# A change to a kernel

A Trainium2 kernel in raw Bass. Each change is traced through the code before it is run; then its result is given, and at the end why.

## The inputs

From the reference program:

~~~python
D_MODEL = 1024
BATCH = 1
SEQ = 256
DEPTH = 1
DEC_BATCH = 1
DEC_SEQ = 2048
PAST_LEN = 128
N_ATTN_HEADS = 4
QK_DIM = 64
V_DIM = 2 * QK_DIM
ATTN_WIDTH = N_ATTN_HEADS * V_DIM
QK_WIDTH = N_ATTN_HEADS * 2 * QK_DIM
N_FOURIER_GROUPS = 4
FOURIER_GROUP_DIM = 128
FOURIER_WIDTH = N_FOURIER_GROUPS * FOURIER_GROUP_DIM
MIX_WIDTH = ATTN_WIDTH + FOURIER_WIDTH
IN_WIDTH = 2 * QK_WIDTH + ATTN_WIDTH + FOURIER_WIDTH
D_FF = -(-8 * D_MODEL // (3 * 256)) * 256
ROPE_THETA = 10000.0
Q_BLOCK = 128
LN_EPS = 1e-5
ALPHA = (2 * DEPTH) ** 0.25
BETA = (8 * DEPTH) ** -0.25
N_MOD = 6
kernel_name = 'hymba_fnet_diffattn_deepnorm_encoder'
_drawn_inputs = setup_inputs
def setup_inputs(seed: int = 0) -> dict:
    key = jax.random.key(seed)
    ks = jax.random.split(key, 24)
    nrm = lambda k, shape, s: jax.random.normal(k, shape, jnp.float32) * s
    w_in = nrm(ks[4], (DEPTH, D_MODEL, IN_WIDTH), D_MODEL ** -0.5)
    v_scale = jnp.concatenate([jnp.ones((2 * QK_WIDTH,), jnp.float32),
                               jnp.full((ATTN_WIDTH,), BETA, jnp.float32),
                               jnp.ones((FOURIER_WIDTH,), jnp.float32)])
    w_in = w_in * v_scale
    return {
        'x_prompt': nrm(ks[0], (BATCH, SEQ, D_MODEL), 1.0),
        'x_sample': nrm(ks[1], (DEC_BATCH, DEC_SEQ, D_MODEL), 1.0),
        'c_prompt': nrm(ks[2], (BATCH, D_MODEL), 1.0),
        'c_sample': nrm(ks[3], (DEC_BATCH, D_MODEL), 1.0),
        'w_ada': nrm(ks[5], (DEPTH, D_MODEL, N_MOD * D_MODEL), 0.1 * D_MODEL ** -0.5),
        'b_ada': nrm(ks[6], (DEPTH, N_MOD * D_MODEL), 0.01),
        'w_in': w_in,
        'lambda_q1': nrm(ks[7], (DEPTH, QK_DIM), 0.1),
        'lambda_k1': nrm(ks[8], (DEPTH, QK_DIM), 0.1),
        'lambda_q2': nrm(ks[9], (DEPTH, QK_DIM), 0.1),
        'lambda_k2': nrm(ks[10], (DEPTH, QK_DIM), 0.1),
        'subln_g': 1.0 + nrm(ks[11], (DEPTH, V_DIM), 0.02),
        'w_fourier': nrm(ks[12], (DEPTH, N_FOURIER_GROUPS, FOURIER_GROUP_DIM, FOURIER_GROUP_DIM), FOURIER_GROUP_DIM ** -0.5),
        'w_out': nrm(ks[13], (DEPTH, MIX_WIDTH, D_MODEL), BETA * MIX_WIDTH ** -0.5),
        'ln1_g': 1.0 + nrm(ks[14], (DEPTH, D_MODEL), 0.02),
        'ln1_b': nrm(ks[15], (DEPTH, D_MODEL), 0.02),
        'w_gate': nrm(ks[16], (DEPTH, D_MODEL, D_FF), BETA * D_MODEL ** -0.5),
        'w_up': nrm(ks[17], (DEPTH, D_MODEL, D_FF), BETA * D_MODEL ** -0.5),
        'w_down': nrm(ks[18], (DEPTH, D_FF, D_MODEL), BETA * D_FF ** -0.5),
        'ln2_g': 1.0 + nrm(ks[19], (DEPTH, D_MODEL), 0.02),
        'ln2_b': nrm(ks[20], (DEPTH, D_MODEL), 0.02),
    }
def setup_inputs(seed=0):
    import zlib
    import numpy as np
    out = dict(_drawn_inputs(seed))
    spreads = {}
    factors = {'lambda_q1': 31.712,
     'lambda_k1': 49.64,
     'lambda_q2': 24.467,
     'lambda_k2': 38.392,
     'subln_g': 61.69,
     'ln1_g': 23.651,
     'ln1_b': 23.459,
     'ln2_g': 23.545,
     'ln2_b': 24.214,
     'w_gate': 4.852,
     'w_up': 4.733,
     'w_down': 4.731}
    for name, (base, spread) in spreads.items():
        noise = np.random.default_rng([zlib.crc32(name.encode()), seed]).standard_normal(out[name].shape)
        drawn = base * np.exp(spread * noise) if base else spread * noise
        out[name] = __import__('jax').numpy.asarray(drawn.astype(out[name].dtype))
    for name, factor in factors.items():
        out[name] = (out[name] * factor).astype(out[name].dtype)
    return out
~~~

## The kernel

This version passes the check below. Parts that the changes do not touch are left out, as marked.

~~~python
from contextlib import ExitStack
import concourse.bass as bass
from concourse import mybir
F32 = mybir.dt.float32
F32R = mybir.dt.float32r
ALU = mybir.AluOpType
ACT = mybir.ActivationFunctionType
AX_X = mybir.AxisListType.X
P = 128
D = 1024
KD = D // P
PROMPT, SAMPLE = 256, 2048
PT, ST = PROMPT // P, SAMPLE // P
NT = PT + ST
HEADS, QK, MAPS = 4, 64, 2
# ... lines 16 to 31 left out
    def sb(self, name, shape, dt=F32):
        return self.ctx.enter_context(self.nc.sbuf_tensor(f"{self.tag}_{name}", shape, dt))
# ... lines 34 to 42 left out
class Chain:
# ... lines 44 to 47 left out
    def wait(self):
        self.eng.drain()
# ... lines 50 to 68 left out
def modulation(nc, keep, cT, w_ada, b_ada, mod_rows, lam_in):
    with ExitStack() as ctx:
# ... lines 71 to 115 left out
        def _(pe):
# ... lines 117 to 128 left out
            nc.tensor.matmul(lamb[:, 0:1], keep["ones"][0:1, :], lam_s[:, 5:6], start=True, stop=True).then_inc(lamb_done, 1)
# ... lines 130 to 135 left out
        def _(dve):
            chain = Chain(dve)
            nc.vector.memset(keep["ones"][:], 1.0).then_inc(kept, 1)
# ... lines 139 to 161 left out
            nc.vector.tensor_scalar(keep["subln_g"][:], keep["subln"][:], 1.0 - LAMBDA_INIT, None, ALU.mult)
# ... lines 163 to 167 left out
def project(nc, keep, x, w_in, rope, q_d, k_d, v_d, u_d):
    with ExitStack() as ctx:
# ... lines 170 to 246 left out
        def _(act):
            def split_h(t, slot):
# ... lines 249 to 251 left out
                nc.scalar.activation(h_hi[:, slot, :, :], h_raw[:], ACT.Copy).then_inc(hhi_done, 1)
            def copy_qk(t):
# ... lines 254 to 256 left out
                nc.scalar.activation(qk_cols[:], qk_tp[:], ACT.Copy).then_inc(qk_copied, 1)
            split_h(0, 0)
            for k in range(KD):
                act.wait_ge(w_landed[k % 2], 16 * (k // 2 + 1))
                nc.scalar.activation(w_hi[:, k, :], w_raw[:, k % 2, :], ACT.Copy).then_inc(w_hi_done, 1)
            def body(t, slot):
# ... lines 263 to 267 left out
                for c in (2, 3):
                    act.wait_ge(chunk_done[c], t + 1)
                    nc.scalar.activation(out[:, 0, c * 512:(c + 1) * 512], acc[:, c, :], ACT.Copy).then_inc(vu_out, 1)
# ... lines 271 to 344 left out
        def _(dve):
# ... lines 346 to 375 left out
                nc.vector.tensor_tensor(w_lo[:, k, :], w_raw[:, k % 2, :], w_hi[:, k, :].bitcast(F32),
                                        ALU.subtract).then_inc(w_lo_done, 1)
            def body(t, slot, loads):
                if not last(t):
                    counts[1 - slot] = 16 * loads
                    norm(t + 1, 1 - slot)
                    modulate(t + 1, 1 - slot)
                if at(t, 1):
                    dve.wait_ge(qk_out, 2 * t)
                half = QK // 2
                for c in (0, 1):
                    dve.wait_ge(chunk_done[c], t + 1)
                    if c == 0:
                        dve.wait_ge(rot_landed[slot], 16 * ((t - slot) // 2 + 1) if isinstance(t, int) else rot_value[slot])
                    src = acc[:, c, :].rearrange("p (m d) -> p m d", d=QK)
                    direct = turned[:, c, 0, :].rearrange("p (m d) -> p m d", d=QK)
                    cross = turned[:, c, 1, :].rearrange("p (m d) -> p m d", d=QK)
                    def table(which, a, b):
                        return rot[:, slot, which, a:b].unsqueeze(1).to_broadcast([P, 8, b - a])
                    nc.vector.tensor_tensor(direct, src, table(0, 0, QK), ALU.mult)
                    nc.vector.tensor_tensor(cross[:, :, 0:half], src[:, :, half:QK], table(1, 0, half), ALU.mult)
                    nc.vector.tensor_tensor(cross[:, :, half:QK], src[:, :, 0:half], table(1, half, QK),
                                            ALU.mult).then_inc(turned_done, 1)
            rot_value = {}
            body(0, 0, 1)
            body(1, 1, 2)
            pass
            with dve.Fori(0, (NT - 4) // 2) as j:
                pass
                rot_value[0], rot_value[1] = 16 * j + 32, 16 * j + 32
                body(2 + 2 * j, 0, j + 2)
                body(3 + 2 * j, 1, j + 3)
                pass
            pass
            body(NT - 2, 0, NT // 2)
            body(NT - 1, 1, 0)
class Step:
    def __init__(self, quad, c, head, n=None):
        self.quad, self.c, self.head, self.n = quad, c, head, n
        self.N = 4 * quad + c
        self.half = 2 * quad + c // 2
        self.known = isinstance(self.N, int)
        self.odd = c % 2
    def at(self, least):
        return not self.known or self.N >= least
    def back(self, by):
        m = self.c - by
        return Step(self.quad + m // 4, m % 4, self.head)
def head_steps(eng, step):
    for n in range(8):
        step(Step(n // 4, n % 4, 0, n))
    with eng.Fori(0, 2) as j:
        for c in range(4):
            step(Step(2 + j, c, 0))
    with eng.Fori(1, HEADS) as head:
        for n in range(4):
            step(Step(4 * head, n, head, n))
        with eng.Fori(0, 3) as j:
            for c in range(4):
                step(Step(4 * head + 1 + j, c, head))
    total = HEADS * ST
    for n in range(5):
        step(Step((total + n) // 4, n % 4, HEADS - 1, ST + n))
def attention_sample(nc, keep, q_d, k_d, v_d, att_d):
    with ExitStack() as ctx:
        s = Scope(nc, ctx, "att")
        LAST = HEADS * ST
        ITEMS_W = 4
        HALF = ST // 2 * P
        k_raw = s.sb("k_raw", [P, MAPS, ST * P])
        v_raw = s.sb("v_raw", [P, ST, P])
        k_t = s.sb("k_t", [P, MAPS, ST * P], F32R)
        v_hi = s.sb("v_hi", [P, ST, P], F32R)
        v_lo = s.sb("v_lo", [P, ST, P], F32R)
        q_raw = s.sb("q_raw", [P, 2, MAPS, 2 * P])
        q_t = s.sb("q_t", [P, 2, 2, MAPS, 2 * P], F32R)
        e = s.sb("e", [P, 4, MAPS, ST * P])
        w_hi = s.sb("w_hi", [P, 2, ST, 2 * P], F32R)
        w_lo = s.sb("w_lo", [P, 2, ST, 2 * P], F32R)
        peak = s.sb("peak", [P, MAPS, 4])
# ... lines 456 to 462 stand in the diff
        halves = s.sb("halves", [P, 2])
        f_out = s.sb("f_out", [P, 2 * P])
        sc = s.ps("sc", [P, ST * P])
        ring = s.ps("ring", [P, 2, 4, P])
        o = s.ps("o", [P, 2, 512])
        k_landed, v_landed = s.sem("k_landed"), s.sem("v_landed")
        q_landed = [s.sem("q_landed0"), s.sem("q_landed1")]
        khi_done, klo_done, vhi_done, vlo_done = (s.sem(x) for x in ("khi_done", "klo_done", "vhi_done", "vlo_done"))
        qhi_done, qsplit_done = s.sem("qhi_done"), s.sem("qsplit_done")
        ring_full, ring_read, whi_done = s.sem("ring_full"), s.sem("ring_read"), s.sem("whi_done")
        s_done, peak_done, exp_done = s.sem("s_done"), s.sem("peak_done"), s.sem("exp_done")
        w_done, pv_done = s.sem("w_done"), s.sem("pv_done")
        z_done, z2_done, x_done, var_done = s.sem("z_done"), s.sem("z2_done"), s.sem("x_done"), s.sem("var_done")
        pow_done, diag_done, fb_done, f_done = s.sem("pow_done"), s.sem("diag_done"), s.sem("fb_done"), s.sem("f_done")
        ready = s.sem("ready")
        ratio_done, w2_done = s.sem("ratio_done"), s.sem("w2_done")
        stored = s.sem("stored")
        def items(st):
            return ITEMS_W * (st.N - 2)
        def turning(st):
            return st.at(2) and not (st.known and st.N > LAST + 1)
        def weighing(st):
            return st.at(1) and not (st.known and st.N > LAST)
        block = ctx.enter_context(nc.Block())
        @block.sync
        def _(sp):
            def load_q(m, index, slot):
                if not isinstance(m, int) or m >= 2:
                    sp.wait_ge(qsplit_done, m - 1)
                for half in range(2):
                    sp.dma_start(q_raw[half * QK:(half + 1) * QK, slot, :, :],
                                 q_d.rearrange("p (m c) q -> p c m q", m=MAPS)[index]).then_inc(q_landed[slot], 16)
            def load_kv(head):
                if not isinstance(head, int):
                    sp.wait_ge(klo_done, 4 * head)
                for mp in range(MAPS):
                    for half in range(2):
                        src = k_d.rearrange("(h g) (m c) q -> h m c g q", h=HEADS, m=MAPS)[head][mp][:, 1:]
                        sp.dma_start(k_raw[half * QK:(half + 1) * QK, mp, :].rearrange("c (g q) -> c g q", q=2 * P),
                                     src).then_inc(k_landed, 16)
                if not isinstance(head, int):
                    sp.wait_ge(vlo_done, 2 * head)
                for half in range(2):
                    kts = slice(half * ST // 2, (half + 1) * ST // 2)
                    sp.dma_start(v_raw[:, kts, :],
                                 v_d[:LAST].rearrange("(h t) p d -> h p t d", t=ST)[head][:, kts]).then_inc(v_landed, 16)
            load_q(0, 1, 0)
            load_kv(0)
            load_q(1, 2, 1)
            with sp.Fori(1, HEADS) as head:
                load_q(8 * head - 6, 9 * head - 6, 0)
                load_q(8 * head - 5, 9 * head - 5, 1)
                load_kv(head)
                with sp.Fori(0, 2) as j:
                    load_q(8 * head - 4 + 2 * j, 9 * head - 4 + 2 * j, 0)
                    load_q(8 * head - 3 + 2 * j, 9 * head - 3 + 2 * j, 1)
                load_q(8 * head, 9 * head + 1, 0)
                load_q(8 * head + 1, 9 * head + 2, 1)
            with sp.Fori(0, 3) as j:
                load_q(LAST // 2 - 6 + 2 * j, LAST // 2 - 2 + 2 * j, 0)
                load_q(LAST // 2 - 5 + 2 * j, LAST // 2 - 1 + 2 * j, 1)
            for i in range(2):
                load_q(LAST // 2 + i, LAST // 2 + 2 + i, i)
        @block.tensor
        def _(pe):
            def turn(r, slot, blocks):
                if not isinstance(r, int) or r >= 2:
                    pe.wait_ge(ring_read, r - 1)
                for i, b in enumerate(blocks):
                    m = nc.tensor.transpose(ring[:, slot, i, :], b, keep["ident"][:])
                m.then_inc(ring_full, 1)
            def scores(st, mp):
                for h in range(2):
                    x = 4 * st.N + 2 * mp + h
                    if not st.known or x >= 2:
                        pe.wait_ge(exp_done, x - 1)
                    if st.n == 0:
                        pe.wait_ge(klo_done, 4 * st.head + 2 * mp + h + 1)
                    for c in (2 * h, 2 * h + 1):
                        cols = slice(c * 512, (c + 1) * 512)
                        tokens = slice(st.odd * P, st.odd * P + P)
                        nc.tensor.matmul(sc[:, cols], q_t[:, st.c // 2, 0, mp, tokens], k_t[:, mp, cols], start=True, stop=False)
                        m = nc.tensor.matmul(sc[:, cols], q_t[:, st.c // 2, 1, mp, tokens], k_t[:, mp, cols],
                                             start=False, stop=True)
                    m.then_inc(s_done, 1)
            def weighted(st, part):
                p_slot = (st.c - 3) // 2 % 2
                quarter = part + (0 if st.odd else 2)
                for kt in range(quarter * 4, quarter * 4 + 4):
                    dst = o[:, p_slot, 0:2 * P]
                    nc.tensor.matmul(dst, v_hi[:, kt, :], w_hi[:, p_slot, kt, :], start=(kt == 0), stop=False)
                    nc.tensor.matmul(dst, v_lo[:, kt, :], w_hi[:, p_slot, kt, :], start=False, stop=False)
                    m = nc.tensor.matmul(dst, v_hi[:, kt, :], w_lo[:, p_slot, kt, :], start=False, stop=(kt == ST - 1))
                if part == 1:
                    m.then_inc(pv_done, 1)
            def turn_w(st, item):
                for i in range(2):
                    first = 4 * (item + i)
                    turn(items(st) + item + i, i,
                         [e[:, (st.c - 2) % 4, 0, kt * P:(kt + 1) * P] for kt in range(first, first + 4)])
            def step(st):
                live = not st.known or st.N < LAST
                if live:
                    if not st.odd:
                        pe.wait_ge(qsplit_done, st.half + 1)
                    scores(st, 0)
                if st.odd and 5 <= (st.N if st.known else 5):
                    p = st.half - 2
                    pe.wait_ge(z2_done, p + 1)
                    for i in range(2):
                        m = nc.tensor.matmul(o[:, (st.c - 5) // 2 % 2, 2 * P + i:2 * P + i + 1], z2[:, i * P:(i + 1) * P],
                                             keep["ones"][:, 0:1], start=True, stop=True)
                    m.then_inc(x_done, 1)
                if not st.odd and 6 <= (st.N if st.known else 6):
                    p = st.half - 3
                    pe.wait_ge(diag_done, p + 1)
                    nc.tensor.matmul(o[:, (st.c - 6) // 2 % 2, 2 * P:4 * P], keep["ones"][:],
                                     diag[:].rearrange("p i q -> p (i q)"), start=True, stop=True).then_inc(fb_done, 1)
                if turning(st):
                    pe.wait_ge(w_done, st.N - 1)
                    turn_w(st, 0)
                pv = st.at(3) and not (st.known and st.N > LAST + 2)
                if pv:
                    if st.odd:
                        p = st.half - 1
                        if not st.known or p >= 2:
                            pe.wait_ge(f_done, p - 1)
                    if st.n == 3:
                        pe.wait_ge(vlo_done, 2 * st.head + 1)
                    if st.c == 0 and st.n in (None, 4):
                        pe.wait_ge(vlo_done, 2 * st.head + 2)
                    if not st.odd:
                        pe.wait_ge(ring_read, items(st))
                        weighted(st, 0)
                if live:
                    scores(st, 1)
                if turning(st):
                    pe.wait_ge(w2_done, st.N - 1)
                    turn_w(st, 2)
                if pv:
                    if st.odd:
                        pe.wait_ge(ring_read, items(st) + 2)
                        weighted(st, 0)
                    weighted(st, 1)
            head_steps(pe, step)
        @block.scalar
        def _(act):
            def split_q(slot, landed):
                act.wait_ge(q_landed[slot], landed)
                for form in range(2):
                    m = nc.scalar.activation(q_t[:, slot, form, :, :], q_raw[:, slot, :, :], ACT.Copy)
                m.then_inc(qhi_done, 1)
            def split_w(st, item):
                t = st.back(2)
                for i in range(item, item + 2):
                    act.wait_ge(ring_full, items(st) + i + 1)
                    if i == 0 and st.at(6):
                        act.wait_ge(pv_done, 2 * (t.half - 2) + 2)
                    nc.scalar.activation(w_hi[:, t.c // 2, 4 * i:4 * i + 4, t.c % 2 * P:t.c % 2 * P + P],
                                         ring[:, i % 2, :, :], ACT.Copy).then_inc(whi_done, 1)
            split_q(0, 32)
            split_q(1, 32)
            def step(st):
                live = not st.known or st.N < LAST
                if st.n == 0 and live:
                    act.wait_ge(k_landed, 64 * (st.head + 1))
                    if st.at(1):
                        act.wait_ge(s_done, 4 * st.N)
                    for i in range(4):
                        cols = slice(i % 2 * HALF, (i % 2 + 1) * HALF)
                        nc.scalar.activation(k_t[:, i // 2, cols], k_raw[:, i // 2, cols], ACT.Copy).then_inc(khi_done, 1)
                for mp in range(MAPS):
                    if turning(st):
                        split_w(st, 2 * mp)
                    if not live:
                        continue
                    act.wait_ge(peak_done, 2 * st.N + mp + 1)
                    for h in range(2):
                        cols = slice(h * HALF, (h + 1) * HALF)
                        nc.scalar.activation(e[:, st.c, mp, cols], sc[:, cols], ACT.Exp, bias=peak[:, mp, 2:3],
                                             scale=QK ** -0.5, accum_out=sums[:, st.c % 2, h, mp:mp + 1]).then_inc(exp_done, 1)
                if live and st.odd:
                    split_q(st.c // 2, 32 * (st.quad + 2))
                if live and st.n in (1, 2):
                    half = st.n - 1
                    if half == 0:
                        act.wait_ge(v_landed, 32 * (st.head + 1))
                    if st.at(16):
                        act.wait_ge(pv_done, 16 * st.head - 1 + half)
                    kts = slice(8 * half, 8 * half + 8)
                    nc.scalar.activation(v_hi[:, kts, :], v_raw[:, kts, :], ACT.Copy).then_inc(vhi_done, 1)
# ... lines 654 to 662 stand in the diff
                                         scale=keep["lam_scale"][:, 0:1]).then_inc(z2_done, 1)
                if not st.odd and 6 <= (st.N if st.known else 6):
                    p = st.half - 3
                    act.wait_ge(f_done, p + 1)
                    act.dma_start(att_d[p], f_out[:]).then_inc(stored, 16)
            head_steps(act, step)
            act.wait_ge(stored, 16 * LAST // 2)
        @block.gpsimd
        def _(pool):
            def split_q(m, slot):
                pool.drain()
                pool.wait_ge(qhi_done, m + 1)
                for form in range(2):
                    rows = slice(QK - form * QK, 2 * QK - form * QK)
                    m_ = nc.gpsimd.tensor_tensor(q_t[rows, slot, form, :, :], q_raw[rows, slot, :, :],
                                                 q_t[rows, slot, form, :, :].bitcast(F32), ALU.subtract)
                m_.then_inc(qsplit_done, 1)
                pool.drain()
            split_q(0, 0)
            split_q(1, 1)
            def step(st):
                live = not st.known or st.N < LAST
                if weighing(st):
                    r, b = (st.c - 1) % 2, (st.c - 1) % 4
                    pool.wait_ge(ratio_done, st.N)
                    nc.gpsimd.tensor_tensor(e[:, b, 1, HALF:], e[:, b, 1, HALF:], ratio[:, r:r + 1].to_broadcast([P, HALF]),
                                            ALU.mult)
                    pool.drain()
                    nc.gpsimd.tensor_tensor(e[:, b, 0, HALF:], e[:, b, 0, HALF:], e[:, b, 1, HALF:], ALU.add).then_inc(w2_done, 1)
                if st.odd and 5 <= (st.N if st.known else 5):
                    p = st.half - 2
                    pool.wait_ge(var_done, p + 1)
                    nc.gpsimd.tensor_tensor(var[:, 3, :], var[:, 2, :], halves[:], ALU.pow).then_inc(pow_done, 1)
                if live and st.odd:
                    split_q(st.half + 2, st.c // 2)
                if live and st.n in (1, 2):
                    half = st.n - 1
                    pool.wait_ge(vhi_done, 2 * st.head + half + 1)
                    kts = slice(8 * half, 8 * half + 8)
                    nc.gpsimd.tensor_tensor(v_lo[:, kts, :], v_raw[:, kts, :], v_hi[:, kts, :].bitcast(F32),
                                            ALU.subtract).then_inc(vlo_done, 1)
            pool.wait_ge(ready, 1)
            head_steps(pool, step)
        @block.vector
        def _(dve):
            nc.vector.memset(halves[:], -0.5).then_inc(ready, 1)
            def highest(st, mp):
                for h in range(2):
                    dve.wait_ge(s_done, 4 * st.N + 2 * mp + h + 1)
                    if h == 0 and st.at(1):
                        dve.wait_ge(exp_done, 4 * st.N + 2 * mp - 2)
                    nc.vector.reduce_max(peak[:, mp, h:h + 1], sc[:, h * HALF:(h + 1) * HALF], AX_X)
                dve.drain()
                nc.vector.tensor_scalar(peak[:, mp, 2:3], peak[:, mp, 0:1], peak[:, mp, 1:2], -(QK ** -0.5),
                                        ALU.max, ALU.mult).then_inc(peak_done, 1)
            def split_k(st, i):
                dve.wait_ge(khi_done, 4 * st.head + i + 1)
                cols = slice(i % 2 * HALF, (i % 2 + 1) * HALF)
                nc.vector.tensor_tensor(k_t[QK:, i // 2, cols], k_raw[QK:, i // 2, cols], k_t[QK:, i // 2, cols].bitcast(F32),
                                        ALU.subtract).then_inc(klo_done, 1)
            def split_w(st, item):
                t = st.back(2)
                cols = slice(t.c % 2 * P, t.c % 2 * P + P)
                for i in range(item, item + 2):
                    dve.wait_ge(whi_done, items(st) + i + 1)
                    nc.vector.tensor_tensor(w_lo[:, t.c // 2, 4 * i:4 * i + 4, cols], ring[:, i % 2, :, :],
                                            w_hi[:, t.c // 2, 4 * i:4 * i + 4, cols].bitcast(F32),
                                            ALU.subtract).then_inc(ring_read, 1)
            def step(st):
                live = not st.known or st.N < LAST
                if st.n == 0 and live:
                    split_k(st, 0)
                    split_k(st, 1)
                if live:
                    highest(st, 0)
                if turning(st):
                    split_w(st, 0)
                if st.n == 0 and live:
                    split_k(st, 2)
                    split_k(st, 3)
                if weighing(st):
                    t = st.back(1)
                    r = t.c % 2
                    dve.wait_ge(exp_done, 4 * st.N)
                    nc.vector.tensor_tensor(total[:, t.c, :], sums[:, r, 0, :], sums[:, r, 1, :], ALU.add)
                    dve.drain()
                    nc.vector.reciprocal(ratio[:, 2:3], total[:, t.c, 1:2])
                    dve.drain()
                    nc.vector.tensor_scalar(ratio[:, r:r + 1], ratio[:, 2:3], total[:, t.c, 0:1], keep["neg_lam"][:, 0:1],
                                            ALU.mult, ALU.mult).then_inc(ratio_done, 1)
                if st.odd and 5 <= (st.N if st.known else 5):
                    p, slot = st.half - 2, (st.c - 5) // 2 % 2
                    dve.wait_ge(x_done, p + 1)
                    for i in range(2):
                        nc.vector.tensor_scalar(var[:, 5, i:i + 1], o[:, slot, 2 * P + i:2 * P + i + 1], var[:, 4, i:i + 1],
                                                keep["lam_scale"][:, 0:1], ALU.is_le, ALU.mult)
                    nc.vector.scalar_tensor_tensor(var[:, 0, :], o[:, slot, 2 * P:2 * P + 2], 1.0 / P, var[:, 1, :],
                                                   ALU.mult, ALU.add)
                    dve.drain()
                    nc.vector.tensor_scalar(var[:, 2, :], var[:, 0, :], 1e-30, None, ALU.max).then_inc(var_done, 1)
                if live:
                    highest(st, 1)
                if weighing(st):
                    dve.drain()
                    nc.vector.scalar_tensor_tensor(e[:, t.c, 0, 0:HALF], e[:, t.c, 1, 0:HALF], ratio[:, r:r + 1],
                                                   e[:, t.c, 0, 0:HALF], ALU.mult, ALU.add).then_inc(w_done, 1)
                if turning(st):
                    split_w(st, 2)
                if st.odd and 5 <= (st.N if st.known else 5):
                    p, slot = st.half - 2, (st.c - 5) // 2 % 2
                    dve.wait_ge(pow_done, p + 1)
                    if not st.known or p >= 1:
                        dve.wait_ge(fb_done, p)
                    for i in range(2):
                        m = nc.vector.tensor_scalar(diag[:, i, :], keep["ident"][:], var[:, 3, i:i + 1],
                                                    var[:, 5, i:i + 1], ALU.mult, ALU.mult)
                    m.then_inc(diag_done, 1)
                if not st.odd and 4 <= (st.N if st.known else 4) and not (st.known and st.N > LAST + 2):
                    first = (st.c - 4) % 4
                    nc.vector.tensor_scalar(var[:, 0, :], total[:, first:first + 2, 0], keep["lam_scale"][:, 0:1], None,
                                            ALU.mult)
                    dve.drain()
                    nc.vector.scalar_tensor_tensor(var[:, 1, :], var[:, 0, :], EPS, var[:, 0, :], ALU.mult, ALU.mult)
                    nc.vector.scalar_tensor_tensor(var[:, 4, :], var[:, 0, :], F32_MAX, var[:, 0, :], ALU.mult, ALU.mult)
                if not st.odd and 6 <= (st.N if st.known else 6):
                    p, slot = st.half - 3, (st.c - 6) // 2 % 2
                    dve.wait_ge(fb_done, p + 1)
# ... lines 790 to 796 stand in the diff
    with ExitStack() as ctx:
        s = Scope(nc, ctx, "atp")
        FIRST, U = HEADS * ST, HEADS * PT
        q_raw = s.sb("q_raw", [P, MAPS, HEADS, 2 * P])
        k_raw = s.sb("k_raw", [P, MAPS, HEADS, 2 * P])
        v_raw = s.sb("v_raw", [P, U, P])
        v_hi = s.sb("v_hi", [P, U, P], F32R)
        v_lo = s.sb("v_lo", [P, U, P], F32R)
        q_t = s.sb("q_t", [P, 2, MAPS, HEADS, 2 * P], F32R)
        k_t = s.sb("k_t", [P, MAPS, HEADS, 2 * P], F32R)
        e = s.sb("e", [P, U, MAPS, PT * P])
        w_hi = s.sb("w_hi", [P, HEADS, PT, 2 * P], F32R)
        w_lo = s.sb("w_lo", [P, HEADS, PT, 2 * P], F32R)
        peak = s.sb("peak", [P, U, MAPS])
        bias = s.sb("bias", [P, U, MAPS])
        sums = s.sb("sums", [P, U, MAPS])
        ratio = s.sb("ratio", [P, 3, U])
        z = s.sb("z", [P, HEADS, 2 * P])
        z2 = s.sb("z2", [P, HEADS, 2 * P])
        var = s.sb("var", [P, 7, U])
        halves = s.sb("halves", [P, U])
        diag = s.sb("diag", [P, U, P])
        f_out = s.sb("f_out", [P, HEADS, 2 * P])
        bank = s.ps("bank", [P, 8, 512])
        in_landed, hi_done, lo_done = s.sem("in_landed"), s.sem("hi_done"), s.sem("lo_done")
        s_done, peak_done, exp_done, w_done = s.sem("s_done"), s.sem("peak_done"), s.sem("exp_done"), s.sem("w_done")
        w_turned, whi_done, wlo_done = s.sem("w_turned"), s.sem("whi_done"), s.sem("wlo_done")
        pv_done, z2_done, x_done = s.sem("pv_done"), s.sem("z2_done"), s.sem("x_done")
        var_done, pow_done, diag_done = s.sem("var_done"), s.sem("pow_done"), s.sem("diag_done")
        fb_done, f_done, stored = s.sem("fb_done"), s.sem("f_done"), s.sem("stored")
        block = ctx.enter_context(nc.Block())
        @block.sync
        def _(sp):
            for dst, src in ((k_raw, k_d), (q_raw, q_d)):
                for mp in range(MAPS):
                    for half in range(2):
                        sp.dma_start(dst[half * QK:(half + 1) * QK, mp, :, :],
                                     src.rearrange("(h g) (m c) q -> g m c h q", h=HEADS, m=MAPS)[0][mp]).then_inc(in_landed, 16)
            sp.dma_start(v_raw[:], v_d[FIRST:FIRST + U].rearrange("u p d -> p u d")).then_inc(in_landed, 16)
            sp.wait_ge(f_done, HEADS)
            sp.dma_start(att_d[FIRST // 2:FIRST // 2 + HEADS].rearrange("h p q -> p h q"), f_out[:]).then_inc(stored, 16)
            sp.wait_ge(stored, 16)
        @block.scalar
        def _(act):
            act.wait_ge(in_landed, 16 * 9)
            nc.scalar.activation(k_t[:], k_raw[:], ACT.Copy).then_inc(hi_done, 1)
            nc.scalar.activation(q_t[:, 0], q_raw[:], ACT.Copy)
            nc.scalar.activation(q_t[:, 1], q_raw[:], ACT.Copy).then_inc(hi_done, 1)
            nc.scalar.activation(v_hi[:], v_raw[:], ACT.Copy).then_inc(hi_done, 1)
            act.wait_ge(peak_done, 1)
            for u in range(U):
                for mp in range(MAPS):
                    ins = nc.scalar.activation(e[:, u, mp, :], bank[:, u, mp * 256:mp * 256 + 256], ACT.Exp,
                                               bias=bias[:, u, mp:mp + 1], scale=QK ** -0.5,
                                               accum_out=sums[:, u, mp:mp + 1])
                ins.then_inc(exp_done, 1)
            for h in range(HEADS):
                act.wait_ge(w_turned, h + 1)
                nc.scalar.activation(w_hi[:, h, :, :].rearrange("p t q -> p (t q)"), bank[:, h, :], ACT.Copy).then_inc(whi_done, 1)
            for h in range(HEADS):
                act.wait_ge(pv_done, h + 1)
                nc.scalar.activation(z[:, h, :], bank[:, 4 + h, 0:2 * P], ACT.Copy)
                nc.scalar.activation(z2[:, h, :], bank[:, 4 + h, 0:2 * P], ACT.Square,
                                     scale=keep["lam_scale"][:, 0:1]).then_inc(z2_done, 1)
        @block.gpsimd
        def _(pool):
            pool.wait_ge(var_done, 1)
            nc.gpsimd.tensor_tensor(var[:, 4, :], var[:, 3, :], halves[:], ALU.pow).then_inc(pow_done, 1)
        @block.tensor
        def _(pe):
            pe.wait_ge(lo_done, 2)
            for u in range(U):
                for mp in range(MAPS):
                    dst = bank[:, u, mp * 256:mp * 256 + 256]
                    tokens = slice(u % 2 * P, u % 2 * P + P)
                    nc.tensor.matmul(dst, q_t[:, 0, mp, u // 2, tokens], k_t[:, mp, u // 2, :], start=True, stop=False)
                    m = nc.tensor.matmul(dst, q_t[:, 1, mp, u // 2, tokens], k_t[:, mp, u // 2, :], start=False, stop=True)
                m.then_inc(s_done, 1)
            for h in range(HEADS):
                pe.wait_ge(w_done, 2 * h + 2)
# ... lines 877 to 890 left out
            pe.wait_ge(z2_done, HEADS)
            for u in range(U):
                m = nc.tensor.matmul(bank[:, 0, u:u + 1], z2[:, u // 2, u % 2 * P:u % 2 * P + P], keep["ones"][:, 0:1],
                                     start=True, stop=True)
            m.then_inc(x_done, 1)
            pe.wait_ge(diag_done, 1)
            for h in range(HEADS):
                nc.tensor.matmul(bank[:, 4 + h, 2 * P:4 * P], keep["ones"][:], diag[:, 2 * h:2 * h + 2, :].rearrange("p i q -> p (i q)"),
                                 start=True, stop=True).then_inc(fb_done, 1)
        @block.vector
        def _(dve):
# ... lines 902 to 912 left out
            dve.drain()
# ... lines 914 to 917 left out
            dve.drain()
# ... lines 919 to 922 left out
            dve.drain()
# ... lines 924 to 930 left out
            dve.wait_ge(x_done, 1)
# ... lines 932 to 935 left out
            dve.drain()
# ... lines 937 to 942 left out
            for h in range(HEADS):
                dve.wait_ge(fb_done, h + 1)
                nc.vector.scalar_tensor_tensor(f_out[:, h, :], z[:, h, :], keep["subln_g"][:, 0:1], bank[:, 4 + h, 2 * P:4 * P],
                                               ALU.mult, ALU.mult).then_inc(f_done, 1)
def fourier_sample(nc, keep, u_d, w_f, chan, tab_s, four_d):
    with ExitStack() as ctx:
# ... lines 949 to 980 left out
        def _(sp):
# ... lines 982 to 993 left out
            for g in range(GROUPS):
                sp.wait_ge(combined, GROUPS + 1 + g + 1)
                for half in range(2):
                    cols = slice(half * SAMPLE // 2, (half + 1) * SAMPLE // 2)
# ... lines 998 to 1041 left out
        def _(act):
            def split_tab(i):
# ... lines 1044 to 1046 left out
                nc.scalar.activation(tab_hi[:, i % 2, :], tab_raw[:, i % 2, :], ACT.Copy).then_inc(thi_done, 1)
            act.wait_ge(chan_done, 1)
            for tr in range(2):
                nc.scalar.activation(chan_hi[:, tr, :], bank[:, tr, :], ACT.Copy).then_inc(chi_done, 1)
            split_tab(0)
            for i, (par, tr, k) in enumerate(steps):
                if tr == 0:
                    act.wait_ge(fold_done, par * HT + k + 1)
                    src = fold if par == 0 else u_raw
                    nc.scalar.activation(fold_hi[:, par, k, :], src[:, k, :], ACT.Copy).then_inc(fhi_done, 1)
                if i + 1 < len(steps):
                    split_tab(i + 1)
                if k == HT - 1:
                    act.wait_ge(tab_used, i + 1)
                    for g in range(GROUPS):
                        nc.scalar.activation(sum_hi[:, tr, g, :], bank[:, 4 * tr + g, :], ACT.Copy).then_inc(shi_done, 1)
                    if tr == 1:
                        for g in range(GROUPS):
# ... lines 1065 to 1067 left out
                            nc.scalar.activation(direct[:, g % 2, :], bank[:, g, :], ACT.Copy).then_inc(direct_done, 1)
# ... lines 1069 to 1118 left out
def fourier_prompt(nc, keep, u_d, w_f, chan, tab_p, four_d):
    with ExitStack() as ctx:
# ... lines 1121 to 1138 left out
        mixed, f_done, stored = s.sem("mixed"), s.sem("f_done"), s.sem("stored")
        block = ctx.enter_context(nc.Block())
        @block.sync
        def _(sp):
# ... lines 1143 to 1146 left out
            sp.wait_ge(f_done, GROUPS)
# ... lines 1148 to 1177 left out
        def _(act):
            act.wait_ge(landed, 64)
            nc.scalar.activation(u_hi[:], u_raw[:], ACT.Copy).then_inc(hi_done, 1)
            nc.scalar.activation(tab_hi[:], tab_raw[:], ACT.Copy).then_inc(hi_done, 1)
            act.wait_ge(chan_done, 1)
            nc.scalar.activation(chan_hi[:], bank[:, 0:2, :], ACT.Copy).then_inc(hi_done, 1)
            for g in range(GROUPS):
                act.wait_ge(sums_done, g + 1)
                nc.scalar.activation(sum_hi[:, g, :], bank[:, 4 + g, :], ACT.Copy).then_inc(shi_done, 1)
        @block.vector
        def _(dve):
# ... lines 1189 to 1197 left out
            for g in range(GROUPS):
                dve.wait_ge(mixed, g + 1)
                nc.vector.tensor_copy(f[:, g, :], bank[:, g, 0:PROMPT]).then_inc(f_done, 1)
# ... lines 1201 to 1212 left out
def mix_out(nc, keep, x, att_d, four_d, w_out, mod_rows, ln_g, ln_b, x1_d, h2_d):
    with ExitStack() as ctx:
# ... lines 1215 to 1287 left out
        def _(act):
            def split(t, slot, pair):
# ... lines 1290 to 1292 left out
                nc.scalar.activation(m_hi[:, slot, :, :], m_raw[:, slot, :, :], ACT.Copy).then_inc(mhi_done, 1)
            for k in range(KD):
                act.wait_ge(w_landed[k % 2], 16 * (k // 2 + 1))
                nc.scalar.activation(w_hi[:, k, :], w_raw[:, k % 2, :], ACT.Copy).then_inc(w_hi_done, 1)
# ... lines 1297 to 1313 left out
        def _(pool):
# ... lines 1315 to 1321 left out
            def step(t, slot, pair):
# ... lines 1323 to 1332 left out
                if within(t, 0):
# ... lines 1334 to 1340 left out
                    pool.drain()
# ... lines 1342 to 1371 left out
        def _(dve):
# ... lines 1373 to 1378 left out
            dve.drain()
            def variance(stage, slot, src, done):
                for i in range(2):
                    nc.vector.bn_stats(stats[:, stage, i, :], src[:, slot, i * 512:(i + 1) * 512])
                dve.drain()
                nc.vector.bn_aggr(mv[:, stage, slot, 0:2], stats[:, stage, :, :])
                dve.drain()
# ... lines 1386 to 1389 left out
            def step(t, slot, pair):
                here = within(t, 0)
                before = within(back(t, 1), 0)
                if here:
# ... lines 1394 to 1399 left out
                    dve.drain()
# ... lines 1401 to 1403 left out
                    dve.drain()
# ... lines 1405 to 1417 left out
def ffn(nc, keep, h2_d, x1_d, w_gu, w_dn, mod_rows, ln_g, ln_b, y):
    with ExitStack() as ctx:
# ... lines 1420 to 1525 left out
        def _(act):
            def split_w(i, G):
# ... lines 1528 to 1533 left out
                nc.scalar.activation(w_hi[:, i, :], w_raw[:, i, :], ACT.Copy).then_inc(whi_done[i], 1)
            def split_h(b):
                for j in range(TILES):
# ... lines 1537 to 1540 left out
                    nc.scalar.activation(h_hi[:, :, j * P:(j + 1) * P], h_in[:, T % 2, :, :], ACT.Copy).then_inc(hhi_done, 1)
# ... lines 1542 to 1544 left out
            def step(b, part, G):
                split_w(2, G)
                for i in range(2):
                    U = 2 * G + i
                    for c in range(2):
# ... lines 1550 to 1556 left out
                        nc.scalar.activation(a_hi[:, i, c * HALF:(c + 1) * HALF], a_raw[:, c, :], ACT.Copy).then_inc(ahi_done[c], 1)
# ... lines 1558 to 1563 left out
        def _(pool):
# ... lines 1565 to 1567 left out
            def finish(T):
# ... lines 1569 to 1573 left out
                pool.drain()
# ... lines 1575 to 1638 left out
        def _(dve):
# ... lines 1640 to 1644 left out
            def finish(T):
# ... lines 1646 to 1649 left out
                dve.drain()
# ... lines 1651 to 1653 left out
                dve.drain()
                for i in range(2):
                    nc.vector.bn_stats(stats[:, i, :], res[:, slot, i * 512:(i + 1) * 512])
                dve.drain()
                nc.vector.bn_aggr(mv[:, slot, 0:2], stats[:])
                dve.drain()
# ... lines 1660 to 1667 left out
            def step(b, part, G):
                tail = TILES * (b - 1) if b and is_part(part, 0) else None
                if tail is not None:
                    dve.drain()
# ... lines 1672 to 1682 left out
                dve.drain()
# ... lines 1684 to 1693 left out
            dve.drain()
            for T in range(NT - TILES, NT):
                finish(T)
def layer(nc, debug, a):
# ... lines 1698 to 1709 left out
    with ExitStack() as ctx:
        s = Scope(nc, ctx, "keep")
        keep = {
            "ident": s.sb("ident", [P, P]), "ones": s.sb("ones", [P, P]), "minus_half": s.sb("minus_half", [P, 1]),
            "mod": s.sb("mod", [P, 32, 2]), "neg_lam": s.sb("neg_lam", [P, 4]), "lam_scale": s.sb("lam_scale", [P, 1]),
            "subln": s.sb("subln", [P, 1]), "subln_g": s.sb("subln_g", [P, 1]),
            "ident_in": a["ident"], "subln_in": a["subln_g"],
# ... lines 1717 to 1749 left out
def kernel(**inputs):
# ... lines 1751 to 1754 left out
    arrays = {
# ... lines 1756 to 1760 left out
        "subln_g": i["subln_g"].reshape(P, 1), "w_f": i["w_fourier"][0],
# ... lines 1762 to 1775 left out
~~~

## The check

Each version is built for the chip and then run in the instruction-level simulator with its race detector on. The run must end, and the outputs must be finite and agree with the reference within bounds. A version can fail by a data race, a semaphore race, a deadlock, NaN or inf, wrong values, a read of memory that it has not written, or a refusal by the build. The simulator fills memory that was never written with NaN and refuses most reads of bytes that still belong to an earlier tile.

## Change 1, to the kernel above

~~~diff
--- before.py
+++ after.py
@@ -456,7 +456,7 @@
         sums = s.sb("sums", [P, 2, 2, MAPS])
         total = s.sb("total", [P, 4, MAPS])
         ratio = s.sb("ratio", [P, 4])
-        z = s.sb("z", [P, 2 * P])
+        z = s.sb("z", [P, 2, 2 * P])
         z2 = s.sb("z2", [P, 2 * P])
         var = s.sb("var", [P, 6, 2])
         diag = s.sb("diag", [P, 2, P])
@@ -654,9 +654,9 @@
                 if not st.odd and 4 <= (st.N if st.known else 4) and not (st.known and st.N > LAST + 2):
                     p = st.half - 2
                     act.wait_ge(pv_done, 2 * p + 2)
-                    if not st.known or p >= 1:
-                        act.wait_ge(f_done, p)
-                    nc.scalar.activation(z[:], o[:, (st.c - 4) // 2 % 2, 0:2 * P], ACT.Copy).then_inc(z_done, 1)
+                    if not st.known or p >= 2:
+                        act.wait_ge(f_done, p - 1)
+                    nc.scalar.activation(z[:, (st.c - 4) // 2 % 2, :], o[:, (st.c - 4) // 2 % 2, 0:2 * P], ACT.Copy).then_inc(z_done, 1)
                     if not st.known or p >= 1:
                         act.wait_ge(x_done, p)
                     nc.scalar.activation(z2[:], o[:, (st.c - 4) // 2 % 2, 0:2 * P], ACT.Square,
@@ -790,7 +790,7 @@
                     dve.wait_ge(z_done, p + 1)
                     if not st.known or p >= 1:
                         dve.wait_ge(stored, 16 * p)
-                    nc.vector.scalar_tensor_tensor(f_out[:], z[:], keep["subln_g"][:, 0:1], o[:, slot, 2 * P:4 * P],
+                    nc.vector.scalar_tensor_tensor(f_out[:], z[:, slot, :], keep["subln_g"][:, 0:1], o[:, slot, 2 * P:4 * P],
                                                    ALU.mult, ALU.mult).then_inc(f_done, 1)
             head_steps(dve, step)
 def attention_prompt(nc, keep, q_d, k_d, v_d, att_d):
~~~

### Trace

1. The hunks.
- Hunk 1: `z` grows from `[P, 2 * P]` to `[P, 2, 2 * P]`, adding 1 KiB per partition.
- Hunk 2: ScalarE's wait before the `z` copy goes from `f_done >= p` (p ≥ 1) to `f_done >= p - 1` (p ≥ 2). The copy writes `z[:, (st.c - 4) // 2 % 2, :]` from `o`.
- Hunk 3: VectorE's `f_out` op reads `z[:, slot, :]`.

2. Do the slots agree? ScalarE at even N has p = half − 2: N=4 (c=0) gives p=0, slot (−4)//2%2 = 0; N=6 (c=2) gives p=1, slot (−2)//2%2 = 1. VectorE has p = half − 3, `slot = (st.c - 6) // 2 % 2`: N=6 (c=2) gives p=0, slot 0; N=8 (c=0) gives p=1, slot (−3)%2 = 1. The last pair p=31 is written at N=66 (c=2) into slot 1 and read at N=68 (c=0) from slot 1. Both use p % 2, and `dve.wait_ge(z_done, p + 1)` puts each read after its write.

3. Overwrite of `z`. Slot p%2 was last read for pair p−2, whose op raises `f_done` to p−1. The new wait matches: p=2 needs 1, p=31 needs 30. Inside `Fori` the first p is 2 (N=8), so the value is at least 1. A weaker wait adds no cycle.

4. Space, KiB per partition: `k_raw`, `k_t` 16 each, three `v` buffers 24, `q_raw` 4, `q_t` 8, `e` 64, `w_hi` and `w_lo` 64: 196. New `z` 2, `z2`, `diag`, `f_out` 1 each: 201. The Trainium skill, "SBUF — State Buffer", gives about 208 KiB usable. In bytes: 205,824, plus `peak` 32, `sums` 32, `total` 32, `ratio` 16, `var` 48, `halves` 8, and printed `keep` 512+512+4+256+16+4+4+4 = 1,312, total 207,304 against about 208 KiB. The rest of `keep` is left out. The printed total fits.

5. What else did `f_done >= p` order? `o` is `[P, 2, 512]` fp32, one bank per slot. The Trainium skill, "PSUM — Partial Sum Buffer", states that two engines in one bank and quadrant at once collide, even at disjoint columns or read against read. ScalarE reads bank p%2 twice for pair p.
- Against VectorE's read for p−2 in that bank: `f_done >= p - 1` covers it, and the `is_le` reads of p−2 precede it through `diag_done` and `fb_done`.
- Against TensorE for pair p: `weighted` precedes by `pv_done >= 2p+2`. The `x` matmul waits `z2_done >= p + 1`.
- Is the `z` copy finished when the `z2` op signals? Both neighbours are unchanged in that respect, and the final reader also waits on `z_done`.
- Pair p−1's `fb` matmul and `f_out` read use the other bank.
No bank pair is newly exposed.

6. `z2`: its write waits `x_done >= p`, after the matmuls that read `z2` for p−1. That line is unchanged and sufficient.

7. Do semaphore increments lose an order? The copy raises `z_done` to p+1. VectorE waits `z_done >= p` for pair p−1 at step N = 2p+4, the same step in which ScalarE handles pair p. Before, `f_done >= p` placed increment p+1 after that wait. Now it may come earlier, with the value going p to p+1 before VectorE waits for p. Is the wait ambiguous? All increments come from ScalarE `activation` instructions, each by 1. Increment p+1 is held behind `pv_done >= 2p+2`; for p=1 that is 4, given at N=6. Increment p is followed on ScalarE by the `z2` op, and `act.wait_ge(x_done, p)` aside, TensorE at odd N = 2p+3 waits `z2_done >= p` before it reaches `weighted` at N = 2p+4. So increment p+1 follows completion of the op issued after copy p−1, and reaching p always means copy p−1 landed. The same chain holds for `z2_done` and `x_done`.

8. `f_out` and `stored`: ScalarE still waits `f_done >= p + 1` before `dma_start(att_d[p], f_out[:])` later in the same step, and VectorE waits `stored >= 16 * p` before overwriting, so one store is in flight at a time. `diag` is guarded by `fb_done >= p`; `var` and `total` are never touched by the changed ScalarE lines.

9. Weighing. The riskiest new accesses are the early write of `z[:, p % 2, :]` and the early read of bank p%2. `act.wait_ge(f_done, p - 1)` closes both, since pair p−2 is the last other user of each. Slots match from p=0 to p=31, operands stay fp32 with legal shapes, and the printed space fits with about 5.6 KiB to spare. The version should pass.

Verdict before the run: it passes the check (chance of passing: 88 in 100).

### Result

The version failed with a data race.

~~~text
RaceCondition: Single-core race (core 0)
READ(att_var) without proper synchronization with prior op WRITE(att_var) which is DVE instruction #1602, but this READ is only synchronized with DVE instructions through #1600.
Prior Instruction I-5659 : DVE TensorScalarPtr out=[dt.float32@att_var_set+8:[[12, 128], [1, 2]]] in=[dt.float32@att_var_set:[[12, 128], [1, 2]], 340282346638528860000000000000000000000, dt.float32@att_var_set:[[12, 128], [1, 2]]] op0=AluOpType.mult reverse0=False op1=AluOpType.mult reverse1=False apply_transpose=False is_tensor_scalar_addr=False is_scalar_tensor_tensor=True is_tensor_tensor_scan=False negate_second_output=False 
Current Instruction I-5665 : DVE TensorScalarPtr wait:S[att_x_done]>=32 out=[dt.float32@att_var_set+10:[[12, 128], [1, 1]]] in=[dt.float32@att_o_set+768:[[1024, 128], [1, 1]], dt.float32@att_var_set+8:[[12, 128], [1, 1]], dt.float32@keep_lam_scale_set:[[1, 128], [1, 1]]] op0=AluOpType.is_le reverse0=False op1=AluOpType.mult reverse1=False apply_transpose=False is_tensor_scalar_addr=False is_scalar_tensor_tensor=False is_tensor_tensor_scan=False negate_second_output=False 
~~~

## Trying a fix

The message sets the VectorE `is_le` read of `var[:, 4, 0:1]`, waiting for `x_done` at 32, against the write of `var[:, 4, :]`, #1602. That is p = 31 at N=67, reading what N=66 wrote. The only `drain` after those `var` writes began stands before #1601, hence "through #1600". Before the change ScalarE at N=66 waited for `f_done` 31, raised by the `f_out` op after #1602, and `z2_done` and `x_done` carried that order back. The relaxed `act.wait_ge(f_done, p - 1)` asks only 30. Live odd steps drain in `highest`, and N=65 has `split_w`, whose `whi_done` follows ScalarE's store wait; N=67 has neither. `var[:, 1, :]` is equally exposed. The repair must complete both writes before they are read. A drain after them serves both, and keeps the relaxed wait.

~~~diff
--- before.py
+++ after.py
@@ -785,4 +785,5 @@
                     nc.vector.scalar_tensor_tensor(var[:, 1, :], var[:, 0, :], EPS, var[:, 0, :], ALU.mult, ALU.mult)
                     nc.vector.scalar_tensor_tensor(var[:, 4, :], var[:, 0, :], F32_MAX, var[:, 0, :], ALU.mult, ALU.mult)
+                    dve.drain()
                 if not st.odd and 6 <= (st.N if st.known else 6):
                     p, slot = st.half - 3, (st.c - 6) // 2 % 2
~~~

The drain completes the writes of `var[:, 1, :]` and `var[:, 4, :]` in the step that makes them, so N=67 no longer needs the route over `f_done`. It waits on no other engine, so it adds no cycle, count or space. ScalarE regains the old `f_done` order at its store wait in the same step, so only the `z2_done` and `x_done` path lost an edge. A hidden second fault on that path is the remaining risk. Chance of passing: 92 in 100.

The patched version passed the check.

The pass confirms that completing the `var` writes of N=66 closes the race and that the check finds no second fault behind it; the patched version was not run on a chip. The drain cures the fault but runs in every such even step, also where `highest` or `split_w` already gave the order. The relaxed wait stays. The forecast's "only" omits `z_done`, also raised before ScalarE's store wait.

## Why change 1 failed

The rule comes from the message: a VectorE read of what VectorE wrote needs a drain or a semaphore that covers the write. Before the change the tail had no drain here either; the order came round through ScalarE and TensorE.

The message speaks for the checker; for a chip the Trainium skill is milder. "VectorE: DVE Perf Modes" measured stale per-partition scalars between consecutive ops, but found that one intervening op removes the hazard. The `f_out` op intervenes here, so likely only the checker objects (not run).

The trace in hindsight. Step 5 asked "What else did `f_done >= p` order?" but examined only the banks of `o`. Step 8 then closed with "`var` and `total` are never touched by the changed ScalarE lines". It assumed that a wait protects only buffers used by the engine that waits, though that wait also carried VectorE's progress onward and back to VectorE.

Step 2 followed the slots into the last steps and step 7 followed the semaphores for a general p, but no step ran VectorE's own tail by hand, where `live`, `weighing(st)` and `turning(st)` are all false at N=67. Only `dve.wait_ge(x_done, p + 1)` is then left before the read, and tracing it back would have shown the gap. All of these lines are printed. The slot and space counts in steps 2 to 4 hold; step 9 ranked the wrong access as riskiest, and its "The version should pass" was false.

To carry over. When a wait is loosened, follow every increment issued after it to the engines that wait downstream, including back to the engine that gave the semaphore, and recheck that engine's own reads after writes. Run the epilogue steps by hand, where guards such as `live` skip the drains that cover the steady state.
